# A change to a kernel

A Trainium2 kernel in Tile for eight cores. Each change is traced through the code before it is run; then its result is given, and at the end why.

## The reference

~~~python
import jax, jax.numpy as jnp
from jax import lax
import numpy as np
D_MODEL = 1024
BATCH = 1
SEQ = 1024
DEPTH = 1
CHUNK = 64
Q_BLOCK = 128
POOL_WIDTH = D_MODEL // 2
POOL_WINDOWS = (2, 4, 8, 16)
N_POOL_GROUPS = len(POOL_WINDOWS)
POOL_GROUP = POOL_WIDTH // N_POOL_GROUPS
SB_HEAD_DIM = 64
SB_HEADS = (D_MODEL // 2) // SB_HEAD_DIM
SB_WIDTH = SB_HEADS * SB_HEAD_DIM
IN_WIDTH = POOL_WIDTH + 3 * SB_WIDTH
N_BRANCHES = 2
D_FF = 4 * D_MODEL
RMS_EPS = 1e-6
kernel_name = "hybrid_pool_stickbreak_block"
def rmsnorm(x, gain):
    xf = x.astype(jnp.float32)
    y = xf * lax.rsqrt(jnp.mean(xf * xf, axis=-1, keepdims=True) + RMS_EPS)
    return (y * gain.astype(jnp.float32)).astype(x.dtype)
def multiscale_pool(u, w_pool_mix, pool_scale):
    S = u.shape[1]
    uf = u.astype(jnp.float32)
    cs = jnp.concatenate([jnp.zeros_like(uf[:, :1]), jnp.cumsum(uf, axis=1)], axis=1)
    hi = jnp.arange(S) + 1
    outs = []
    for g, w in enumerate(POOL_WINDOWS):
        c0, c1 = g * POOL_GROUP, (g + 1) * POOL_GROUP
        lo = jnp.maximum(hi - w, 0)
        csg = cs[:, :, c0:c1]
        win_sum = csg[:, hi] - csg[:, lo]
        count = (hi - lo).astype(jnp.float32)[None, :, None]
        pooled = win_sum / count - uf[:, :, c0:c1]
        outs.append(jnp.einsum('bsc,cd->bsd', pooled.astype(u.dtype), w_pool_mix[g]))
    y = jnp.concatenate(outs, axis=-1)
    return y * pool_scale
def stick_breaking_attention(q, k, v):
    S = q.shape[2]
    scale = SB_HEAD_DIM ** -0.5
    outs = []
    for blk in range(S // Q_BLOCK):
        t0, t1 = blk * Q_BLOCK, (blk + 1) * Q_BLOCK
        qb, kb, vb = q[:, :, t0:t1], k[:, :, :t1], v[:, :, :t1]
        z = jnp.einsum('bhqd,bhkd->bhqk', qb, kb).astype(jnp.float32) * scale
        mask = jnp.arange(t1)[None, :] < jnp.arange(t0, t1)[:, None]
        log_1mb = jnp.where(mask, jax.nn.log_sigmoid(-z), 0.0)
        tail = lax.cumsum(log_1mb, axis=3, reverse=True) - log_1mb
        attn = jnp.where(mask, jnp.exp(jax.nn.log_sigmoid(z) + tail), 0.0)
        outs.append(jnp.einsum('bhqk,bhkd->bhqd', attn.astype(vb.dtype), vb))
    return jnp.concatenate(outs, axis=2)
def setup_float32(seed: int = 0) -> dict:
    key = jax.random.key(0)
    ks = jax.random.split(key, 20)
    f32 = jnp.float32
    nrm = lambda k, shape, fan_in: jax.random.normal(k, shape, f32) * (fan_in ** -0.5)
    gain = lambda k, n: 1.0 + 0.02 * jax.random.normal(k, (n,), f32)
    return {
        "x": jax.random.normal(ks[0], (BATCH, SEQ, D_MODEL), f32),
        "g_pre_mix": gain(ks[1], D_MODEL),
        "w_in": nrm(ks[2], (D_MODEL, IN_WIDTH), D_MODEL),
        "w_pool_mix": nrm(ks[3], (N_POOL_GROUPS, POOL_GROUP, POOL_GROUP), POOL_GROUP),
        "pool_scale": gain(ks[4], POOL_WIDTH),
        "w_br_pool": nrm(ks[5], (POOL_WIDTH, D_MODEL), POOL_WIDTH),
        "w_br_sb": nrm(ks[6], (SB_WIDTH, D_MODEL), SB_WIDTH),
        "w_gate": nrm(ks[7], (D_MODEL, N_BRANCHES * D_MODEL), D_MODEL),
        "b_gate": 0.01 * jax.random.normal(ks[8], (N_BRANCHES * D_MODEL,), f32),
        "w_out": nrm(ks[9], (D_MODEL, D_MODEL), D_MODEL),
        "g_post_mix": gain(ks[10], D_MODEL),
        "g_pre_mlp": gain(ks[11], D_MODEL),
        "w_up": nrm(ks[12], (D_MODEL, D_FF), D_MODEL),
        "w_down": nrm(ks[13], (D_FF, D_MODEL), D_FF),
        "g_post_mlp": gain(ks[14], D_MODEL),
    }
def reference_float32(x, g_pre_mix, w_in, w_pool_mix, pool_scale, w_br_pool, w_br_sb,
              w_gate, b_gate, w_out, g_post_mix, g_pre_mlp, w_up, w_down, g_post_mlp):
    B, S, _ = x.shape
    for _layer in range(DEPTH):
        h = rmsnorm(x, g_pre_mix)
        proj = jnp.einsum('bsd,de->bse', h, w_in)
        u_pool = proj[..., :POOL_WIDTH]
        qkv = proj[..., POOL_WIDTH:].reshape(B, S, 3, SB_HEADS, SB_HEAD_DIM)
        q, k, v = (jnp.transpose(qkv[:, :, i], (0, 2, 1, 3)) for i in range(3))
        y_pool = jnp.einsum('bsc,cd->bsd', multiscale_pool(u_pool, w_pool_mix, pool_scale), w_br_pool)
        o_sb = stick_breaking_attention(q, k, v)
        o_sb = jnp.transpose(o_sb, (0, 2, 1, 3)).reshape(B, S, SB_WIDTH)
        y_sb = jnp.einsum('bsc,cd->bsd', o_sb, w_br_sb)
        gates = jax.nn.sigmoid(jnp.einsum('bsd,de->bse', h, w_gate) + b_gate)
        merged = gates[..., :D_MODEL] * y_pool + gates[..., D_MODEL:] * y_sb
        mix = jnp.einsum('bsd,de->bse', merged, w_out)
        x = x + rmsnorm(mix, g_post_mix)
        h2 = rmsnorm(x, g_pre_mlp)
        a = jnp.square(jax.nn.relu(jnp.einsum('bsd,df->bsf', h2, w_up)))
        ff = jnp.einsum('bsf,fd->bsd', a, w_down)
        x = x + rmsnorm(ff, g_post_mlp)
    return x
_drawn_inputs = setup_float32
def setup_float32(seed=0):
    import zlib
    import numpy as np
    out = dict(_drawn_inputs(seed))
    spreads = {}
    factors = {'g_pre_mix': 3.071,
     'pool_scale': 13.29,
     'b_gate': 23.428,
     'g_post_mix': 10.557,
     'g_pre_mlp': 37.414,
     'g_post_mlp': 60.537}
    for name, (base, spread) in spreads.items():
        noise = np.random.default_rng([zlib.crc32(name.encode()), seed]).standard_normal(out[name].shape)
        drawn = base * np.exp(spread * noise) if base else spread * noise
        out[name] = __import__('jax').numpy.asarray(drawn.astype(out[name].dtype))
    for name, factor in factors.items():
        out[name] = (out[name] * factor).astype(out[name].dtype)
    return out
def setup_inputs():
    return {k: jnp.asarray(v).astype(jnp.bfloat16) for k, v in setup_float32(0).items()}
def reference(**inputs):
    out = reference_float32(**{k: v.astype(jnp.float32) for k, v in inputs.items()})
    return jax.tree.map(lambda v: v.astype(jnp.bfloat16), out)
~~~

## The kernel

This version passes the check below.

~~~python
import functools
import ml_dtypes
import numpy as np
from concourse import bass, mybir
from concourse.libnrt import (
    TRN2_NUM_CORES_PER_NODE,
    PhysicalAddress,
    get_dma_mask_from_physical,
    logical_to_physical_core_id,
)
from concourse.kernels.custom_comms.operand import DstId, remote_transfer
BF = mybir.dt.bfloat16
FH = mybir.dt.float16
F32 = mybir.dt.float32
FR = mybir.dt.float32r
ACT = mybir.ActivationFunctionType
ALU = mybir.AluOpType
GROUPS = [list(range(8))]
NODE = TRN2_NUM_CORES_PER_NODE
EPS = 1e-6
WINDOWS = (2, 4, 8, 16)
def input_shard_spec():
    return {
        "w_up": (None, "hbm"),
        "w_down": ("hbm", None),
    }
@functools.cache
def _phys(node_id_4):
    return [logical_to_physical_core_id(lg, node_id_4, trn_type="TRN2") for lg in range(NODE)]
def _peers(arm):
    lg = arm.logical
    base = lg - lg % 8
    return _phys(arm.node_id_4)[base:base + 8], lg % 8
def _pick(mask, n, taken):
    es = [e for e in range(16) if (mask & ~taken) >> e & 1][:n]
    assert len(es) == n
    return sum(1 << e for e in es)
@functools.cache
def _spread(me, peers):
    masks = {p: get_dma_mask_from_physical(me, p) for p in peers}
    cross = 0xFFFF
    for m in masks.values():
        cross &= m
    out, taken = {}, 0
    for p in sorted(peers, key=lambda p: bin(masks[p]).count("1")):
        m = masks[p]
        if bin(m).count("1") == 16:
            m = m & ~cross
        out[p] = _pick(m, 2, taken)
        taken |= out[p]
    return out
@functools.cache
def _pair_plan(node_id_4):
    phys_of = [logical_to_physical_core_id(lg, node_id_4, trn_type="TRN2") for lg in range(NODE)]
    out = {}
    for lg, ps in enumerate(phys_of):
        pd = phys_of[lg ^ 1]
        out[ps] = (pd, get_dma_mask_from_physical(ps, pd))
    return out
def _bands():
    t = np.arange(128)
    d = t[None, :] - t[:, None]
    tab = np.zeros((8, 128, 3, 128), np.float32)
    for c in range(8):
        w = WINDOWS[c // 2]
        eye = (d == 0).astype(np.float32)
        near = ((d >= 0) & (d < w)).astype(np.float32)
        tab[c, :, 0] = near / w - eye
        tab[c, :, 1] = ((d + 128 < w) & (d + 128 >= 0)) / w
        tab[c, :, 2] = near / np.minimum(t + 1, w)[None, :] - eye
    return tab.astype(np.float16)
def kernel(tc, ins, outs):
    nc = tc.nc
    x2 = ins["x"][0]
    out = outs[0][0]
    eye = np.eye(128)
    ki, qi = np.arange(128)[:, None], np.arange(128)[None, :]
    c_id16 = nc.inline_tensor(eye.astype(np.float16), name="c_id16")
    cb = np.stack([eye, np.where(ki < qi, 0.0, -1e30)], 1).astype(ml_dtypes.bfloat16)
    c_b = nc.inline_tensor(np.ascontiguousarray(cb), name="c_b")
    tri = np.stack([-(ki >= qi).astype(np.float32), -np.ones((128, 128), np.float32)], 1)
    c_tri = nc.inline_tensor(np.ascontiguousarray(tri), name="c_tri")
    c_band = nc.inline_tensor(_bands(), name="c_band")
    sp = nc.sync.partition_id()
    POOL = [mybir.EngineType.Pool]
    with (
        tc.sbuf_pool(name="const", bufs=1) as cp,
        tc.sbuf_pool(name="wts", bufs=1) as wp,
        tc.sbuf_pool(name="work", bufs=1) as wk,
        tc.sbuf_pool(name="rg", bufs=1) as rg,
        tc.tile_pool(name="psA", bufs=4, space=bass.MemoryType.PSUM) as psA,
        tc.tile_pool(name="psG", bufs=2, space=bass.MemoryType.PSUM) as psG,
        tc.tile_pool(name="psT", bufs=2, space=bass.MemoryType.PSUM) as psT,
    ):
        class Region:
            def __init__(self, base, size):
                self.base, self.size, self.at, self.tags = base, size, base, {}
            def tile(self, shape, dt, name, tag=None, bufs=1):
                n = int(np.prod(shape[1:])) * (2 if dt in (BF, FH) else 4)
                n = (n + 31) // 32 * 32
                if tag in self.tags:
                    off = self.tags[tag]
                else:
                    off = self.at
                    self.at += n * bufs
                    assert self.at <= self.base + self.size, (name, self.at - self.base, self.size)
                    if tag:
                        self.tags[tag] = off
                kw = dict(tag=tag) if tag else {}
                return rg.tile(list(shape), dt, name=name, offset=off, bufs=bufs, **kw)
            def again(self):
                return Region(self.base, self.size)
        KB = 1024
        early = Region(0, 48 * KB)
        attn = Region(48 * KB, 40 * KB)
        gate = Region(88 * KB, 32 * KB)
        def ps(dt=F32, shape=(128, 512)):
            return psA.tile(list(shape), dt, name="ps", tag="ps")
        def pg_(dt=F32, shape=(128, 512)):
            return psG.tile(list(shape), dt, name="pg", tag="pg")
        def psacc(dt=F32, shape=(128, 512)):
            return psT.tile(list(shape), dt, name="acc", tag="acc")
        cbt = cp.tile([128, 2, 128], BF, name="cbt")
        nc.scalar.dma_start(out=cbt[:], in_=c_b[:, :, :])
        idb, mask = cbt[:, 0, :], cbt[:, 1, :]
        xb = []
        wraw = early.tile([128, 8, 256], BF, name="wraw")
        for r in range(8):
            t = early.tile([128, 1024], BF, name=f"xb{r}")
            nc.sync.dma_start(out=t[:], in_=x2[r * 128:(r + 1) * 128, :])
            xb.append(t)
            if r == 3:
                for i in range(4):
                    off = sp * 64 + (0 if i == 3 else 512 * (i + 1))
                    nc.sync.dma_start(
                        out=wraw[:, :, i * 64:(i + 1) * 64],
                        in_=ins["w_in"][:, bass.ds(off, 64)].rearrange("(k p) c -> p k c", p=128),
                    )
                gpre = cp.tile([128, 8], BF, name="gpre")
                nc.scalar.dma_start(out=gpre[:], in_=ins["g_pre_mix"][:].rearrange("(k p) -> p k", p=128))
        xo = wk.tile([128, 1024], BF, name="xo")
        nc.sync.dma_start(out=xo[:], in_=x2[bass.ds(sp * 128, 128), :])
        id16 = cp.tile([128, 128], FH, name="id16")
        nc.scalar.dma_start(out=id16[:], in_=c_id16[:, :])
        trit = cp.tile([128, 2, 128], FR, name="trit")
        nc.scalar.dma_start(out=trit[:].bitcast(F32), in_=c_tri[:, :, :])
        band = cp.tile([128, 3, 128], FH, name="band")
        nc.sync.dma_start(out=band[:], in_=c_band[bass.ds(sp, 1)].rearrange("o p a b -> p (o a) b"))
        wg = gate.tile([128, 8, 2048], BF, name="wg")
        for i in range(4):
            nc.sync.dma_start(
                out=wg[:, :, i * 512:(i + 1) * 512],
                in_=ins["w_gate"][:, i * 512:(i + 1) * 512].rearrange("(k p) c -> p k c", p=128),
            )
        bg = cp.tile([128, 16], BF, name="bg")
        nc.sync.dma_start(out=bg[:], in_=ins["b_gate"][:].rearrange("(m p) -> p m", p=128))
        wmix = wp.tile([128, 4, 128], BF, name="wmix")
        nc.sync.dma_start(out=wmix[:], in_=ins["w_pool_mix"][:, :, :].rearrange("g p d -> p g d"))
        psc = cp.tile([128, 4], BF, name="psc")
        nc.sync.dma_start(out=psc[:], in_=ins["pool_scale"][:].rearrange("(g p) -> p g", p=128))
        wbp = wp.tile([128, 4, 1024], BF, name="wbp")
        nc.sync.dma_start(out=wbp[:], in_=ins["w_br_pool"][:, :].rearrange("(g p) d -> p g d", p=128))
        wbs = wp.tile([128, 4, 1024], BF, name="wbs")
        nc.sync.dma_start(out=wbs[:], in_=ins["w_br_sb"][:, :].rearrange("(g p) d -> p g d", p=128))
        wo = wp.tile([128, 8, 1024], BF, name="wo")
        nc.sync.dma_start(out=wo[:], in_=ins["w_out"][:, :].rearrange("(k p) d -> p k d", p=128))
        gpm = cp.tile([128, 1024], BF, name="gpm")
        nc.sync.dma_start(out=gpm[:], in_=ins["g_post_mix"][:].partition_broadcast(128))
        gpl = cp.tile([128, 8], BF, name="gpl")
        nc.sync.dma_start(out=gpl[:], in_=ins["g_pre_mlp"][:].rearrange("(k p) -> p k", p=128))
        gpo = cp.tile([128, 1024], BF, name="gpo")
        nc.sync.dma_start(out=gpo[:], in_=ins["g_post_mlp"][:].partition_broadcast(128))
        qT = wk.tile([128, 1024], FH, name="qT")
        kT = wk.tile([128, 1024], FH, name="kT")
        nc.gpsimd.memset(qT[64:128, :], 0.0)
        nc.gpsimd.memset(kT[64:128, :], 0.0)
        nhalf = cp.tile([128, 8], F32, name="nhalf")
        nc.gpsimd.memset(nhalf[:], -0.5)
        ones = cp.tile([128, 128], FH, name="ones")
        nc.gpsimd.memset(ones[:], 1.0)
        epsc = cp.tile([128, 2], F32, name="epsc")
        nc.gpsimd.memset(epsc[:, 0:1], EPS)
        nc.gpsimd.memset(epsc[:, 1:2], float(np.log(0.5)))
        def pool_rsqrt(ss, r, m, scale, w):
            nc.gpsimd.tensor_scalar(out=m, in0=ss, scalar1=scale, scalar2=EPS, op0=ALU.mult, op1=ALU.add)
            nc.gpsimd.tensor_tensor(out=r, in0=m, in1=nhalf[:, 0:w], op=ALU.pow)
        def exchange(dst, body, total, sem=0):
            with tc.collective(replica_groups=GROUPS, shared_outs=[dst], sems=2) as cc:
                passed = cc.remote_sem_update_broadcast(cc.sems[1]).ins
                for arm in tc.SwitchCoreId(POOL, n=2 * NODE):
                    body(cc, arm)
                if total is not None:
                    cc.wait_inc(cc.sems[0], total, acquire=[dst])
                cc.wait_inc(cc.sems[1], passed.remote_sem_inc(), acquire=[dst])
        def all_to_all(dst, src):
            def body(cc, arm):
                peers, me = _peers(arm)
                eng = _spread(int(arm) % NODE, tuple(peers))
                lo = 64 * (me % 2)
                cc.remote_dma_fused([
                    remote_transfer(dst_ids=[DstId(rid=arm.pa.rid, pnc=PhysicalAddress.from_phys(p).pnc)],
                                    dma_engine_mask=eng[p], remote_sem=cc.sems[0].sem,
                                    src=src[:, s, :], dst=dst[lo:lo + 64, me // 2, :])
                    for s, p in enumerate(peers)
                ])
            exchange(dst[:], body, 16)
        def pair_send(dst, src):
            def body(cc, arm):
                pd, msk = _pair_plan(arm.node_id_4)[int(arm) % NODE]
                assert msk == 0xFFFF
                cc.remote_dma_fused([
                    remote_transfer(dst_ids=[DstId(rid=arm.pa.rid, pnc=PhysicalAddress.from_phys(pd).pnc)],
                                    dma_engine_mask=msk, remote_sem=cc.sems[0].sem, src=src, dst=dst)
                ])
            exchange(dst, body, 16)
        gpre32 = cp.tile([128, 8], F32, name="gpre32")
        nc.gpsimd.tensor_copy(out=gpre32[:], in_=gpre[:])
        wi = early.tile([128, 8, 256], FH, name="wi")
        for k in range(8):
            nc.gpsimd.tensor_scalar(out=wi[:, k, :], in0=wraw[:, k, :], scalar1=gpre32[:, k:k + 1], scalar2=None, op0=ALU.mult)
        hT = early.tile([128, 8, 1024], BF, name="hT")
        ssx = cp.tile([128, 8], F32, name="ssx")
        msx = cp.tile([128, 8], F32, name="msx")
        rsx = cp.tile([128, 8], F32, name="rsx")
        rb = attn.tile([128, 1024], F32, name="rb")
        vu = wk.tile([128, 8, 128], FH, name="vu")
        op = wk.tile([128, 8, 128], FH, name="op")
        def squares(r, eng):
            junk = early.tile([128, 1024], BF, name="junk", tag="junk", bufs=2)
            src = xb[r] if r < 8 else xo
            dst = ssx[:, r:r + 1] if r < 8 else sso[:]
            if eng == "a":
                nc.scalar.activation(out=junk[:], in_=src[:], func=ACT.Square, accum_out=dst)
            else:
                nc.vector.scalar_tensor_tensor(out=junk[:], in0=src[:], scalar=1.0, in1=src[:], op0=ALU.mult, op1=ALU.mult, accum_out=dst)
        def flip(r):
            pt = pg_(BF, (128, 8, 128))
            for k in range(8):
                nc.tensor.transpose(pt[:, k, :], xb[r][:, k * 128:(k + 1) * 128], idb)
            nc.vector.tensor_copy(out=hT[:, :, r * 128:(r + 1) * 128], in_=pt[:])
        for h in range(2):
            hs = slice(h * 512, (h + 1) * 512)
            for r in range(4 * h, 4 * h + 4):
                flip(r)
                squares(r, "v" if r in (2, 6) else "a")
            r4 = slice(4 * h, 4 * h + 4)
            pool_rsqrt(ssx[:, r4], rsx[:, r4], msx[:, r4], 1.0 / 1024, 4)
            pq = ps()
            for k in range(8):
                nc.tensor.matmul(pq[:], lhsT=wi[:, k, 0:128], rhs=hT[:, k, hs], start=(k == 0), stop=(k == 7))
            dg = early.tile([128, 4, 128], FH, name="dg", tag="dg", bufs=2)
            for r in range(4):
                nc.vector.tensor_scalar(out=dg[:, r, :], in0=id16[:], scalar1=rsx[:, 4 * h + r:4 * h + r + 1], scalar2=None, op0=ALU.mult)
            prb = ps()
            nc.tensor.matmul(prb[:], lhsT=ones[:], rhs=dg[:].rearrange("p a b -> p (a b)"), start=True, stop=True)
            nc.scalar.copy(out=rb[:, hs], in_=prb[:])
            nc.vector.scalar_tensor_tensor(out=qT[0:64, hs], in0=pq[0:64, :], scalar=0.125, in1=rb[0:64, hs], op0=ALU.mult, op1=ALU.mult)
            nc.vector.tensor_tensor(out=kT[0:64, hs], in0=pq[64:128, :], in1=rb[64:128, hs], op=ALU.mult)
            pv = ps(F32, (128, 4, 128))
            for r in range(4):
                rr = 4 * h + r
                for k in range(8):
                    nc.tensor.matmul(pv[:, r, :], lhsT=hT[:, k, rr * 128:(rr + 1) * 128], rhs=wi[:, k, 128:256], start=(k == 0), stop=(k == 7))
            nc.vector.tensor_tensor(out=vu[:, r4, :], in0=pv[:], in1=rsx[:, r4].unsqueeze(2).to_broadcast([128, 4, 128]), op=ALU.mult)
        for h in range(2):
            pp = ps(F32, (128, 4, 128))
            for r in range(4):
                b = 4 * h + r
                nc.tensor.matmul(pp[:, r, :], lhsT=vu[:, b, :], rhs=band[:, 2 if b == 0 else 0, :], start=True, stop=(b == 0))
                if b:
                    nc.tensor.matmul(pp[:, r, :], lhsT=vu[:, b - 1, :], rhs=band[:, 1, :], start=False, stop=True)
            nc.vector.tensor_copy(out=op[64:128, 4 * h:4 * h + 4, :], in_=pp[64:128])
        poR = wk.tile([128, 4, 128], FH, name="poR")
        all_to_all(poR, op[64:128])
        sso = cp.tile([128, 1], F32, name="sso")
        mso = cp.tile([128, 1], F32, name="mso")
        rso = cp.tile([128, 1], F32, name="rso")
        squares(8, "v")
        pool_rsqrt(sso[:], rso[:], mso[:], 1.0 / 1024, 1)
        hn = early.tile([128, 1024], FH, name="hn")
        nc.gpsimd.tensor_scalar(out=hn[:], in0=xo[:], scalar1=rso[:], scalar2=None, op0=ALU.mult)
        hTo = wk.tile([128, 8, 128], FH, name="hTo")
        pt = pg_(FH, (128, 8, 128))
        for k in range(8):
            nc.tensor.transpose(pt[:, k, :], hn[:, k * 128:(k + 1) * 128], id16[:])
        nc.vector.tensor_tensor(out=hTo[:], in0=pt[:], in1=gpre32[:].unsqueeze(2).to_broadcast([128, 8, 128]), op=ALU.mult)
        def zmat(pz, j, q0, n, diag, last):
            nc.tensor.matmul(pz[:, 0:n], lhsT=kT[:, j * 128:(j + 1) * 128], rhs=qT[:, q0:q0 + n], start=True, stop=False if (diag or not last) else True, skip_group_check=True)
            if diag:
                nc.tensor.matmul(pz[:, 0:128], lhsT=idb, rhs=mask, start=False, stop=last, skip_group_check=True)
        blocks = []
        for h in range(2):
            for j in range(4 * h + 3, -1, -1):
                q0 = max(128 * j, 512 * h)
                blocks.append((h, j, q0, 512 * (h + 1) - q0, j >= 4 * h))
        L, S = {}, {}
        for h, j, q0, n, diag in blocks:
            pz = ps()
            zmat(pz, j, q0, n, diag, True)
            lp = attn.tile([128, n], FR, name=f"L{h}_{j}")
            nc.scalar.activation(out=lp[:], in_=pz[:, 0:n], func=ACT.Softplus)
            L[h, j] = lp
            if j > 0:
                fresh = 128 if diag else 0
                if n == fresh:
                    S[h, j] = lp
                    continue
                s = attn.tile([128, n], FR, name=f"S{h}_{j}")
                if fresh:
                    nc.vector.tensor_copy(out=s[:, 0:128], in_=lp[:, 0:128].bitcast(F32))
                prev = S[h, j + 1]
                nc.vector.tensor_tensor(out=s[:, fresh:n], in0=lp[:, fresh:n].bitcast(F32), in1=prev[:, :].bitcast(F32), op=ALU.add)
                S[h, j] = s
        for h in range(2):
            po = psacc()
            nj = 4 * h + 4
            for j in range(nj):
                q0 = max(128 * j, 512 * h)
                n = 512 * (h + 1) - q0
                diag = j >= 4 * h
                pz = ps()
                zmat(pz, j, q0, n, diag, False)
                lastblk = j == nj - 1
                nc.tensor.matmul(pz[:, 0:n], lhsT=trit[:, 0, :], rhs=L[h, j][:], start=False, stop=lastblk, skip_group_check=True)
                if not lastblk:
                    fresh = 128 if diag else 0
                    nc.tensor.matmul(pz[:, fresh:n], lhsT=trit[:, 1, :], rhs=S[h, j + 1][:], start=False, stop=True, skip_group_check=True)
                at = attn.tile([128, 512], FH, name="at", tag="at", bufs=4)
                nc.scalar.activation(out=at[:, 0:n], in_=pz[:, 0:n], func=ACT.Exp)
                c0 = q0 - 512 * h
                nc.tensor.matmul(po[:, c0:512], lhsT=vu[:, j, :], rhs=at[:, 0:n], start=(j == 0), stop=lastblk, skip_group_check=True)
            nc.vector.tensor_copy(out=op[0:64, 4 * h:4 * h + 4, :], in_=po[0:64, :].rearrange("p (a b) -> p a b", a=4))
        oR = wk.tile([128, 4, 128], FH, name="oR")
        all_to_all(oR, op[0:64])
        bg32 = cp.tile([128, 16], F32, name="bg32")
        nc.gpsimd.tensor_copy(out=bg32[:], in_=bg[:])
        psc32 = cp.tile([128, 4], F32, name="psc32")
        nc.gpsimd.tensor_copy(out=psc32[:], in_=psc[:])
        gpl32 = cp.tile([128, 8], F32, name="gpl32")
        nc.gpsimd.tensor_copy(out=gpl32[:], in_=gpl[:])
        tg = wk.tile([128, 16, 128], F32, name="tg")
        for c in range(4):
            sl = slice(c * 4, (c + 1) * 4)
            pg = pg_(F32, (128, 4, 128))
            for m in range(4):
                mm = c * 4 + m
                for k in range(8):
                    nc.tensor.matmul(pg[:, m, :], lhsT=wg[:, k, mm * 128:(mm + 1) * 128], rhs=hTo[:, k, :], start=(k == 0), stop=(k == 7))
            nc.vector.tensor_tensor(out=tg[:, sl, :], in0=pg[:], in1=bg32[:, sl].unsqueeze(2).to_broadcast([128, 4, 128]), op=ALU.add)
            tanh = nc.scalar.activation(out=tg[:, sl, :], in_=tg[:, sl, :], func=ACT.Tanh, scale=0.5)
        early2 = early.again()
        gate2 = gate.again()
        attn2 = attn.again()
        wu = early2.tile([128, 8, 2048], FH, name="wu")
        for i in range(4):
            nc.sync.dma_start(
                out=wu[:, 2 * i:2 * i + 2, :].bitcast(BF),
                in_=ins["w_up"][i * 256:(i + 1) * 256, :].rearrange("(k p) c -> p k c", p=128),
            )
        wd = attn2.tile([128, 16, 1024], BF, name="wd")
        for i in range(4):
            nc.sync.dma_start(
                out=wd[:, i * 4:(i + 1) * 4, :],
                in_=ins["w_down"][i * 512:(i + 1) * 512, :].rearrange("(k p) c -> p k c", p=128),
            )
        pm = pg_(F32, (128, 4, 128))
        for g in range(4):
            nc.tensor.matmul(pm[:, g, :], lhsT=wmix[:, g, :], rhs=poR[:, g, :], start=True, stop=True)
        ym = wk.tile([128, 4, 128], FH, name="ym")
        nc.vector.tensor_tensor(out=ym[:], in0=pm[:], in1=psc32[:].unsqueeze(2).to_broadcast([128, 4, 128]), op=ALU.mult)
        mp = wk.tile([128, 8, 128], F32, name="mp")
        for c in range(2):
            py = pg_(F32, (128, 4, 128))
            for m in range(4):
                mm = c * 4 + m
                for g in range(4):
                    nc.tensor.matmul(py[:, m, :], lhsT=wbp[:, g, mm * 128:(mm + 1) * 128], rhs=ym[:, g, :], start=(g == 0), stop=(g == 3))
            sl = slice(c * 4, (c + 1) * 4)
            nc.vector.scalar_tensor_tensor(out=mp[:, sl, :], in0=tg[:, sl, :], scalar=1.0, in1=py[:], op0=ALU.add, op1=ALU.mult)
        mT = wk.tile([128, 8, 128], FH, name="mT")
        ms = early2.tile([128, 8, 128], F32, name="ms")
        for c in range(2):
            py = ps(F32, (128, 4, 128))
            for m in range(4):
                mm = c * 4 + m
                for g in range(4):
                    nc.tensor.matmul(py[:, m, :], lhsT=wbs[:, g, mm * 128:(mm + 1) * 128], rhs=oR[:, g, :], start=(g == 0), stop=(g == 3))
            sl = slice(c * 4, (c + 1) * 4)
            nc.vector.scalar_tensor_tensor(out=ms[:, sl, :], in0=tg[:, 8 + c * 4:8 + (c + 1) * 4, :], scalar=1.0, in1=py[:], op0=ALU.add, op1=ALU.mult)
            nc.vector.tensor_tensor(out=mT[:, sl, :], in0=ms[:, sl, :], in1=mp[:, sl, :], op=ALU.add)
        pmx = [psacc(), psacc()]
        for n in range(2):
            for m in range(8):
                nc.tensor.matmul(pmx[n][:], lhsT=mT[:, m, :], rhs=wo[:, m, n * 512:(n + 1) * 512], start=(m == 0), stop=(m == 7))
        stat = cp.tile([128, 16], F32, name="stat")
        def sq(i, p):
            jk = gate2.tile([128, 512], F32, name="jk", tag="jk", bufs=2)
            nc.scalar.activation(out=jk[:], in_=p, func=ACT.Square, accum_out=stat[:, i:i + 1])
        tm = gate2.tile([128, 1024], F32, name="tm")
        x1h = gate2.tile([128, 1024], FH, name="x1h")
        x1 = gate2.tile([128, 1024], F32, name="x1")
        for n in range(2):
            sl = slice(n * 512, (n + 1) * 512)
            sq(n, pmx[n][:])
            nc.vector.tensor_tensor(out=tm[:, sl], in0=pmx[n][:], in1=gpm[:, sl], op=ALU.mult)
        nc.vector.tensor_tensor(out=stat[:, 2:3], in0=stat[:, 0:1], in1=stat[:, 1:2], op=ALU.add)
        nc.scalar.activation(out=stat[:, 3:4], in_=stat[:, 2:3], func=ACT.Ln, scale=0.25 / 1024, bias=epsc[:, 0:1])
        nc.scalar.activation(out=stat[:, 4:5], in_=stat[:, 3:4], func=ACT.Exp, scale=-0.5, bias=epsc[:, 1:2])
        h2T = gate2.tile([128, 8, 128], FH, name="h2T")
        for n in range(2):
            sl = slice(n * 512, (n + 1) * 512)
            nc.vector.scalar_tensor_tensor(out=x1h[:, sl], in0=tm[:, sl], scalar=stat[:, 4:5], in1=xo[:, sl], op0=ALU.mult, op1=ALU.add)
            pt = pg_(FH, (128, 4, 128))
            for k in range(4):
                nc.tensor.transpose(pt[:, k, :], x1h[:, (4 * n + k) * 128:(4 * n + k + 1) * 128], id16[:])
            if n == 0:
                nc.scalar.copy(out=h2T[:, 0:4, :], in_=pt[:])
            else:
                nc.vector.tensor_copy(out=h2T[:, 4:8, :], in_=pt[:])
        h2P = gate2.tile([128, 8, 128], FH, name="h2P")
        pair_send(h2P[:], h2T[:])
        for n in range(2):
            sl = slice(n * 512, (n + 1) * 512)
            nc.vector.scalar_tensor_tensor(out=x1[:, sl], in0=tm[:, sl], scalar=stat[:, 4:5], in1=xo[:, sl], op0=ALU.mult, op1=ALU.add)
            sq(5 + n, x1[:, sl])
        nc.vector.tensor_tensor(out=stat[:, 7:8], in0=stat[:, 5:6], in1=stat[:, 6:7], op=ALU.add)
        nc.scalar.activation(out=stat[:, 8:9], in_=stat[:, 7:8], func=ACT.Ln, scale=1.0 / 1024, bias=epsc[:, 0:1])
        nc.scalar.activation(out=stat[:, 9:10], in_=stat[:, 8:9], func=ACT.Exp, scale=-2.0)
        nc.vector.tensor_scalar(out=stat[:, 9:10], in0=stat[:, 9:10], scalar1=1.0 / 1024, scalar2=None, op0=ALU.mult)
        nc.vector.tensor_scalar(out=stat[:, 10:11], in0=stat[:, 8:9], scalar1=-1.0, scalar2=None, op0=ALU.mult)
        for k in range(8):
            nc.vector.tensor_scalar(out=wu[:, k, :], in0=wu[:, k, :].bitcast(BF), scalar1=gpl32[:, k:k + 1], scalar2=None, op0=ALU.mult)
        aT = gate2.tile([128, 2, 16, 128], BF, name="aT")
        for w, src in ((0, h2T), (1, h2P)):
            for c in range(4):
                pa_ = ps(F32, (128, 4, 128))
                for m in range(4):
                    mm = c * 4 + m
                    for k in range(8):
                        nc.tensor.matmul(pa_[:, m, :], lhsT=wu[:, k, mm * 128:(mm + 1) * 128], rhs=src[:, k, :], start=(k == 0), stop=(k == 7))
                ar = early2.tile([128, 4, 128], F32, name="ar", tag="ar", bufs=2)
                nc.scalar.activation(out=ar[:], in_=pa_[:], func=ACT.Relu)
                nc.vector.tensor_tensor(out=aT[:, w, c * 4:(c + 1) * 4, :], in0=ar[:], in1=ar[:], op=ALU.mult)
        snd = early2.tile([128, 1024], F32, name="snd")
        rcv = attn2.tile([128, 1024], F32, name="rcv")
        ff = wk.tile([128, 1024], F32, name="ff")
        t2 = wk.tile([128, 1024], F32, name="t2")
        for w in (1, 0):
            for n in range(2):
                sl = slice(n * 512, (n + 1) * 512)
                p = psacc()
                for m in range(16):
                    nc.tensor.matmul(p[:], lhsT=aT[:, w, m, :], rhs=wd[:, m, sl], start=(m == 0), stop=(m == 15))
                if w == 1:
                    nc.vector.tensor_copy(out=snd[:, sl], in_=p[:])
                else:
                    nc.vector.tensor_tensor(out=ff[:, sl], in0=p[:], in1=rcv[:, sl], op=ALU.add)
                    sq(11 + n, ff[:, sl])
                    nc.vector.tensor_tensor(out=t2[:, sl], in0=ff[:, sl], in1=gpo[:, sl], op=ALU.mult)
            if w == 1:
                pair_send(rcv[:], snd[:])
        nc.vector.tensor_tensor(out=stat[:, 13:14], in0=stat[:, 11:12], in1=stat[:, 12:13], op=ALU.add)
        nc.scalar.activation(out=stat[:, 14:15], in_=stat[:, 13:14], func=ACT.Ln, scale=stat[:, 9:10], bias=epsc[:, 0:1])
        nc.scalar.activation(out=stat[:, 15:16], in_=stat[:, 14:15], func=ACT.Exp, scale=-0.5, bias=stat[:, 10:11])
        every = early.again().tile([128, 8, 1024], BF, name="every")
        res = wk.tile([128, 1024], BF, name="res")
        for n in range(2):
            sl = slice(n * 512, (n + 1) * 512)
            nc.vector.scalar_tensor_tensor(out=res[:, sl], in0=t2[:, sl], scalar=stat[:, 15:16], in1=x1[:, sl], op0=ALU.mult, op1=ALU.add)
        with tc.collective(replica_groups=GROUPS, shared_outs=[every[:]], sems=1) as cc:
            inc = cc.remote_dma_broadcast_einops(every[:], res[:], remote_sem=cc.sems[0], repeat="R p f -> S p R f")
            cc.wait_inc(cc.sems[0], inc, acquire=[every[:]])
        nc.sync.dma_start(out=out.rearrange("(r p) f -> p r f", p=128), in_=every[:])
~~~

## The check

Each version is built for the chip and then run in the instruction-level simulator with its race detector on. The run must end, and the outputs must be finite and agree with the reference within bounds. A version can fail by a data race, a semaphore race, a deadlock, NaN or inf, wrong values, a read of memory that it has not written, or a refusal by the build. The simulator fills memory that was never written with NaN and refuses most reads of bytes that still belong to an earlier tile. Tile gives a tile its slot at its first write; tiles of one tag take their slots in the order in which the code first writes them, while other ready work may be reordered; a deadlock over slots is found when the kernel is built. The race detector takes semaphore waits and drains, with what follows from them, as order. Queue order serves between TensorE's matmuls and transposes, except in the row-tile case below; on another engine it does not order a compute instruction's write after an earlier compute instruction's read, whatever the distance. It also counts as data races, when nothing orders them, two engines on one PSUM bank and 32-partition quadrant, reads included; two matmuls from different row tiles of one tiling mode into one bank and quadrant; and two Pool instructions in which different Q7 cores both read or both write the same 16 partitions, the cores being counted from each operand's start partition. A wait on an engine's compute instruction covers its earlier compute instructions. Most reads of SBUF or PSUM bytes last written under another tensor's name are refused, padding included.

## Change 1, to the kernel above

~~~diff
--- before.py
+++ after.py
@@ -123,51 +123,59 @@
         cbt = cp.tile([128, 2, 128], BF, name="cbt")
         nc.scalar.dma_start(out=cbt[:], in_=c_b[:, :, :])
         idb, mask = cbt[:, 0, :], cbt[:, 1, :]
+        gpre = cp.tile([128, 8], BF, name="gpre")
+        nc.scalar.dma_start(out=gpre[:], in_=ins["g_pre_mix"][:].rearrange("(k p) -> p k", p=128))
+        id16 = cp.tile([128, 128], FH, name="id16")
+        nc.scalar.dma_start(out=id16[:], in_=c_id16[:, :])
         xb = []
         wraw = early.tile([128, 8, 256], BF, name="wraw")
         for r in range(8):
             t = early.tile([128, 1024], BF, name=f"xb{r}")
             nc.sync.dma_start(out=t[:], in_=x2[r * 128:(r + 1) * 128, :])
             xb.append(t)
-            if r == 3:
+            if r == 1:
                 for i in range(4):
                     off = sp * 64 + (0 if i == 3 else 512 * (i + 1))
                     nc.sync.dma_start(
                         out=wraw[:, :, i * 64:(i + 1) * 64],
                         in_=ins["w_in"][:, bass.ds(off, 64)].rearrange("(k p) c -> p k c", p=128),
                     )
-                gpre = cp.tile([128, 8], BF, name="gpre")
-                nc.scalar.dma_start(out=gpre[:], in_=ins["g_pre_mix"][:].rearrange("(k p) -> p k", p=128))
         xo = wk.tile([128, 1024], BF, name="xo")
         nc.sync.dma_start(out=xo[:], in_=x2[bass.ds(sp * 128, 128), :])
-        id16 = cp.tile([128, 128], FH, name="id16")
-        nc.scalar.dma_start(out=id16[:], in_=c_id16[:, :])
         trit = cp.tile([128, 2, 128], FR, name="trit")
-        nc.scalar.dma_start(out=trit[:].bitcast(F32), in_=c_tri[:, :, :])
+        nc.sync.dma_start(out=trit[:].bitcast(F32), in_=c_tri[:, :, :])
         band = cp.tile([128, 3, 128], FH, name="band")
         nc.sync.dma_start(out=band[:], in_=c_band[bass.ds(sp, 1)].rearrange("o p a b -> p (o a) b"))
-        wg = gate.tile([128, 8, 2048], BF, name="wg")
-        for i in range(4):
-            nc.sync.dma_start(
-                out=wg[:, :, i * 512:(i + 1) * 512],
-                in_=ins["w_gate"][:, i * 512:(i + 1) * 512].rearrange("(k p) c -> p k c", p=128),
-            )
         bg = cp.tile([128, 16], BF, name="bg")
         nc.sync.dma_start(out=bg[:], in_=ins["b_gate"][:].rearrange("(m p) -> p m", p=128))
+        psc = cp.tile([128, 4], BF, name="psc")
+        nc.sync.dma_start(out=psc[:], in_=ins["pool_scale"][:].rearrange("(g p) -> p g", p=128))
+        gpl = cp.tile([128, 8], BF, name="gpl")
+        nc.sync.dma_start(out=gpl[:], in_=ins["g_pre_mlp"][:].rearrange("(k p) -> p k", p=128))
+        wg = gate.tile([128, 8, 2048], BF, name="wg")
+        for i in range(8):
+            nc.sync.dma_start(
+                out=wg[:, :, i * 256:(i + 1) * 256],
+                in_=ins["w_gate"][:, i * 256:(i + 1) * 256].rearrange("(k p) c -> p k c", p=128),
+            )
         wmix = wp.tile([128, 4, 128], BF, name="wmix")
         nc.sync.dma_start(out=wmix[:], in_=ins["w_pool_mix"][:, :, :].rearrange("g p d -> p g d"))
-        psc = cp.tile([128, 4], BF, name="psc")
-        nc.sync.dma_start(out=psc[:], in_=ins["pool_scale"][:].rearrange("(g p) -> p g", p=128))
+        def rows(tile, src, n, per):
+            out_ = []
+            for i in range(0, n, per):
+                d = nc.sync.dma_start(
+                    out=tile[:, i:i + per, :], in_=src[i * 128:(i + per) * 128, :].rearrange("(k p) c -> p k c", p=128)
+                )
+                out_.append(d)
+            return out_
         wbp = wp.tile([128, 4, 1024], BF, name="wbp")
-        nc.sync.dma_start(out=wbp[:], in_=ins["w_br_pool"][:, :].rearrange("(g p) d -> p g d", p=128))
+        rows(wbp, ins["w_br_pool"], 4, 2)
         wbs = wp.tile([128, 4, 1024], BF, name="wbs")
-        nc.sync.dma_start(out=wbs[:], in_=ins["w_br_sb"][:, :].rearrange("(g p) d -> p g d", p=128))
+        rows(wbs, ins["w_br_sb"], 4, 2)
         wo = wp.tile([128, 8, 1024], BF, name="wo")
-        nc.sync.dma_start(out=wo[:], in_=ins["w_out"][:, :].rearrange("(k p) d -> p k d", p=128))
+        rows(wo, ins["w_out"], 8, 2)
         gpm = cp.tile([128, 1024], BF, name="gpm")
         nc.sync.dma_start(out=gpm[:], in_=ins["g_post_mix"][:].partition_broadcast(128))
-        gpl = cp.tile([128, 8], BF, name="gpl")
-        nc.sync.dma_start(out=gpl[:], in_=ins["g_pre_mlp"][:].rearrange("(k p) -> p k", p=128))
         gpo = cp.tile([128, 1024], BF, name="gpo")
         nc.sync.dma_start(out=gpo[:], in_=ins["g_post_mlp"][:].partition_broadcast(128))
         qT = wk.tile([128, 1024], FH, name="qT")
@@ -215,9 +223,13 @@
             exchange(dst, body, 16)
         gpre32 = cp.tile([128, 8], F32, name="gpre32")
         nc.gpsimd.tensor_copy(out=gpre32[:], in_=gpre[:])
+        bg32 = cp.tile([128, 16], F32, name="bg32")
+        psc32 = cp.tile([128, 4], F32, name="psc32")
+        gpl32 = cp.tile([128, 8], F32, name="gpl32")
+        nc.scalar.preload_act_table_set("softplus")
         wi = early.tile([128, 8, 256], FH, name="wi")
         for k in range(8):
-            nc.gpsimd.tensor_scalar(out=wi[:, k, :], in0=wraw[:, k, :], scalar1=gpre32[:, k:k + 1], scalar2=None, op0=ALU.mult)
+            nc.vector.tensor_scalar(out=wi[:, k, :], in0=wraw[:, k, :], scalar1=gpre32[:, k:k + 1], scalar2=None, op0=ALU.mult)
         hT = early.tile([128, 8, 1024], BF, name="hT")
         ssx = cp.tile([128, 8], F32, name="ssx")
         msx = cp.tile([128, 8], F32, name="msx")
@@ -238,30 +250,34 @@
             for k in range(8):
                 nc.tensor.transpose(pt[:, k, :], xb[r][:, k * 128:(k + 1) * 128], idb)
             nc.vector.tensor_copy(out=hT[:, :, r * 128:(r + 1) * 128], in_=pt[:])
-        for h in range(2):
-            hs = slice(h * 512, (h + 1) * 512)
-            for r in range(4 * h, 4 * h + 4):
-                flip(r)
-                squares(r, "v" if r in (2, 6) else "a")
-            r4 = slice(4 * h, 4 * h + 4)
-            pool_rsqrt(ssx[:, r4], rsx[:, r4], msx[:, r4], 1.0 / 1024, 4)
-            pq = ps()
+        def project(g):
+            cs, r2 = slice(g * 256, (g + 1) * 256), slice(2 * g, 2 * g + 2)
+            pool_rsqrt(ssx[:, r2], rsx[:, r2], msx[:, r2], 1.0 / 1024, 2)
+            pq = ps(F32, (128, 256))
             for k in range(8):
-                nc.tensor.matmul(pq[:], lhsT=wi[:, k, 0:128], rhs=hT[:, k, hs], start=(k == 0), stop=(k == 7))
-            dg = early.tile([128, 4, 128], FH, name="dg", tag="dg", bufs=2)
-            for r in range(4):
-                nc.vector.tensor_scalar(out=dg[:, r, :], in0=id16[:], scalar1=rsx[:, 4 * h + r:4 * h + r + 1], scalar2=None, op0=ALU.mult)
-            prb = ps()
+                nc.tensor.matmul(pq[:], lhsT=wi[:, k, 0:128], rhs=hT[:, k, cs], start=(k == 0), stop=(k == 7))
+            dg = early.tile([128, 2, 128], FH, name="dg", tag="dg", bufs=2)
+            for r in range(2):
+                nc.vector.tensor_scalar(out=dg[:, r, :], in0=id16[:], scalar1=rsx[:, 2 * g + r:2 * g + r + 1], scalar2=None, op0=ALU.mult)
+            prb = ps(F32, (128, 256))
             nc.tensor.matmul(prb[:], lhsT=ones[:], rhs=dg[:].rearrange("p a b -> p (a b)"), start=True, stop=True)
-            nc.scalar.copy(out=rb[:, hs], in_=prb[:])
-            nc.vector.scalar_tensor_tensor(out=qT[0:64, hs], in0=pq[0:64, :], scalar=0.125, in1=rb[0:64, hs], op0=ALU.mult, op1=ALU.mult)
-            nc.vector.tensor_tensor(out=kT[0:64, hs], in0=pq[64:128, :], in1=rb[64:128, hs], op=ALU.mult)
-            pv = ps(F32, (128, 4, 128))
-            for r in range(4):
-                rr = 4 * h + r
+            nc.scalar.copy(out=rb[:, cs], in_=prb[:])
+            nc.vector.scalar_tensor_tensor(out=qT[0:64, cs], in0=pq[0:64, :], scalar=0.125, in1=rb[0:64, cs], op0=ALU.mult, op1=ALU.mult)
+            nc.vector.tensor_tensor(out=kT[0:64, cs], in0=pq[64:128, :], in1=rb[64:128, cs], op=ALU.mult)
+            pv = ps(F32, (128, 2, 128))
+            for r in range(2):
+                rr = 2 * g + r
                 for k in range(8):
                     nc.tensor.matmul(pv[:, r, :], lhsT=hT[:, k, rr * 128:(rr + 1) * 128], rhs=wi[:, k, 128:256], start=(k == 0), stop=(k == 7))
-            nc.vector.tensor_tensor(out=vu[:, r4, :], in0=pv[:], in1=rsx[:, r4].unsqueeze(2).to_broadcast([128, 4, 128]), op=ALU.mult)
+            nc.vector.tensor_tensor(out=vu[:, r2, :], in0=pv[:], in1=rsx[:, r2].unsqueeze(2).to_broadcast([128, 2, 128]), op=ALU.mult)
+        for g in range(4):
+            for r in (2 * g, 2 * g + 1):
+                flip(r)
+                squares(r, "a")
+            project(g)
+        nc.gpsimd.tensor_copy(out=bg32[:], in_=bg[:])
+        nc.gpsimd.tensor_copy(out=psc32[:], in_=psc[:])
+        nc.gpsimd.tensor_copy(out=gpl32[:], in_=gpl[:])
         for h in range(2):
             pp = ps(F32, (128, 4, 128))
             for r in range(4):
@@ -275,10 +291,10 @@
         sso = cp.tile([128, 1], F32, name="sso")
         mso = cp.tile([128, 1], F32, name="mso")
         rso = cp.tile([128, 1], F32, name="rso")
-        squares(8, "v")
+        squares(8, "a")
         pool_rsqrt(sso[:], rso[:], mso[:], 1.0 / 1024, 1)
         hn = early.tile([128, 1024], FH, name="hn")
-        nc.gpsimd.tensor_scalar(out=hn[:], in0=xo[:], scalar1=rso[:], scalar2=None, op0=ALU.mult)
+        nc.vector.tensor_scalar(out=hn[:], in0=xo[:], scalar1=rso[:], scalar2=None, op0=ALU.mult)
         hTo = wk.tile([128, 8, 128], FH, name="hTo")
         pt = pg_(FH, (128, 8, 128))
         for k in range(8):
@@ -332,12 +348,6 @@
             nc.vector.tensor_copy(out=op[0:64, 4 * h:4 * h + 4, :], in_=po[0:64, :].rearrange("p (a b) -> p a b", a=4))
         oR = wk.tile([128, 4, 128], FH, name="oR")
         all_to_all(oR, op[0:64])
-        bg32 = cp.tile([128, 16], F32, name="bg32")
-        nc.gpsimd.tensor_copy(out=bg32[:], in_=bg[:])
-        psc32 = cp.tile([128, 4], F32, name="psc32")
-        nc.gpsimd.tensor_copy(out=psc32[:], in_=psc[:])
-        gpl32 = cp.tile([128, 8], F32, name="gpl32")
-        nc.gpsimd.tensor_copy(out=gpl32[:], in_=gpl[:])
         tg = wk.tile([128, 16, 128], F32, name="tg")
         for c in range(4):
             sl = slice(c * 4, (c + 1) * 4)
@@ -348,21 +358,22 @@
                     nc.tensor.matmul(pg[:, m, :], lhsT=wg[:, k, mm * 128:(mm + 1) * 128], rhs=hTo[:, k, :], start=(k == 0), stop=(k == 7))
             nc.vector.tensor_tensor(out=tg[:, sl, :], in0=pg[:], in1=bg32[:, sl].unsqueeze(2).to_broadcast([128, 4, 128]), op=ALU.add)
             tanh = nc.scalar.activation(out=tg[:, sl, :], in_=tg[:, sl, :], func=ACT.Tanh, scale=0.5)
+        order = mybir.DependencyInfo(mybir.DependencyClass.NoSync, mybir.DependencyReason.DATA)
+        table = nc.scalar.preload_act_table_set("natural_log_exp_and_others")
+        tc.add_manual_dep(table.ins, tanh.ins.name, order, reason="after the last tanh")
         early2 = early.again()
         gate2 = gate.again()
         attn2 = attn.again()
+        arrived = cp.tile([1, 1], FH, name="arrived")
+        gatekeeper = nc.gpsimd.tensor_copy(out=arrived[:], in_=oR[0:1, 0, 0:1])
         wu = early2.tile([128, 8, 2048], FH, name="wu")
-        for i in range(4):
-            nc.sync.dma_start(
-                out=wu[:, 2 * i:2 * i + 2, :].bitcast(BF),
-                in_=ins["w_up"][i * 256:(i + 1) * 256, :].rearrange("(k p) c -> p k c", p=128),
-            )
         wd = attn2.tile([128, 16, 1024], BF, name="wd")
-        for i in range(4):
-            nc.sync.dma_start(
-                out=wd[:, i * 4:(i + 1) * 4, :],
-                in_=ins["w_down"][i * 512:(i + 1) * 512, :].rearrange("(k p) c -> p k c", p=128),
-            )
+        held = []
+        for i in range(8):
+            held.append(nc.sync.dma_start(out=wu[:, i, :].bitcast(BF), in_=ins["w_up"][i * 128:(i + 1) * 128, :]))
+        held += rows(wd, ins["w_down"], 16, 2)
+        for d in held:
+            tc.add_manual_dep(d.ins, gatekeeper.ins.name, mybir.DependencyInfo(mybir.DependencyClass.Sync, mybir.DependencyReason.DATA), reason="after the exchange")
         pm = pg_(F32, (128, 4, 128))
         for g in range(4):
             nc.tensor.matmul(pm[:, g, :], lhsT=wmix[:, g, :], rhs=poR[:, g, :], start=True, stop=True)
@@ -395,28 +406,27 @@
         stat = cp.tile([128, 16], F32, name="stat")
         def sq(i, p):
             jk = gate2.tile([128, 512], F32, name="jk", tag="jk", bufs=2)
-            nc.scalar.activation(out=jk[:], in_=p, func=ACT.Square, accum_out=stat[:, i:i + 1])
-        tm = gate2.tile([128, 1024], F32, name="tm")
-        x1h = gate2.tile([128, 1024], FH, name="x1h")
+            a = nc.scalar.activation(out=jk[:], in_=p, func=ACT.Square, accum_out=stat[:, i:i + 1])
+            tc.add_manual_dep(a.ins, table.ins.name, order, reason="table first")
+        tm = gate2.tile([128, 1024], FH, name="tm")
         x1 = gate2.tile([128, 1024], F32, name="x1")
+        h2T = gate2.tile([128, 8, 128], FH, name="h2T")
+        dgs = gate2.tile([128, 128], FH, name="dgs")
         for n in range(2):
             sl = slice(n * 512, (n + 1) * 512)
             sq(n, pmx[n][:])
             nc.vector.tensor_tensor(out=tm[:, sl], in0=pmx[n][:], in1=gpm[:, sl], op=ALU.mult)
+        hps = [pg_(F32, (128, 4, 128)) for n in range(2)]
+        for k in range(8):
+            nc.tensor.matmul(hps[k // 4][:, k % 4, :], lhsT=xo[:, k * 128:(k + 1) * 128], rhs=idb, start=(k % 4 == 0), stop=False, skip_group_check=True)
         nc.vector.tensor_tensor(out=stat[:, 2:3], in0=stat[:, 0:1], in1=stat[:, 1:2], op=ALU.add)
         nc.scalar.activation(out=stat[:, 3:4], in_=stat[:, 2:3], func=ACT.Ln, scale=0.25 / 1024, bias=epsc[:, 0:1])
         nc.scalar.activation(out=stat[:, 4:5], in_=stat[:, 3:4], func=ACT.Exp, scale=-0.5, bias=epsc[:, 1:2])
-        h2T = gate2.tile([128, 8, 128], FH, name="h2T")
-        for n in range(2):
-            sl = slice(n * 512, (n + 1) * 512)
-            nc.vector.scalar_tensor_tensor(out=x1h[:, sl], in0=tm[:, sl], scalar=stat[:, 4:5], in1=xo[:, sl], op0=ALU.mult, op1=ALU.add)
-            pt = pg_(FH, (128, 4, 128))
-            for k in range(4):
-                nc.tensor.transpose(pt[:, k, :], x1h[:, (4 * n + k) * 128:(4 * n + k + 1) * 128], id16[:])
-            if n == 0:
-                nc.scalar.copy(out=h2T[:, 0:4, :], in_=pt[:])
-            else:
-                nc.vector.tensor_copy(out=h2T[:, 4:8, :], in_=pt[:])
+        nc.vector.tensor_scalar(out=dgs[:], in0=id16[:], scalar1=stat[:, 4:5], scalar2=None, op0=ALU.mult)
+        for k in range(8):
+            nc.tensor.matmul(hps[k // 4][:, k % 4, :], lhsT=tm[:, k * 128:(k + 1) * 128], rhs=dgs[:], start=False, stop=(k % 4 == 3), skip_group_check=True)
+        nc.scalar.copy(out=h2T[:, 0:4, :], in_=hps[0][:])
+        nc.vector.tensor_copy(out=h2T[:, 4:8, :], in_=hps[1][:])
         h2P = gate2.tile([128, 8, 128], FH, name="h2P")
         pair_send(h2P[:], h2T[:])
         for n in range(2):
@@ -443,8 +453,11 @@
                 nc.vector.tensor_tensor(out=aT[:, w, c * 4:(c + 1) * 4, :], in0=ar[:], in1=ar[:], op=ALU.mult)
         snd = early2.tile([128, 1024], F32, name="snd")
         rcv = attn2.tile([128, 1024], F32, name="rcv")
-        ff = wk.tile([128, 1024], F32, name="ff")
-        t2 = wk.tile([128, 1024], F32, name="t2")
+        ff = gate2.tile([128, 1024], F32, name="ff")
+        halves = [wk.tile([128, 8, 512], BF, name=f"half{n}") for n in range(2)]
+        for h in halves:
+            nc.gpsimd.memset(h[:], 0.0)
+        t2 = gate2.tile([128, 1024], F32, name="t2")
         for w in (1, 0):
             for n in range(2):
                 sl = slice(n * 512, (n + 1) * 512)
@@ -462,12 +475,27 @@
         nc.vector.tensor_tensor(out=stat[:, 13:14], in0=stat[:, 11:12], in1=stat[:, 12:13], op=ALU.add)
         nc.scalar.activation(out=stat[:, 14:15], in_=stat[:, 13:14], func=ACT.Ln, scale=stat[:, 9:10], bias=epsc[:, 0:1])
         nc.scalar.activation(out=stat[:, 15:16], in_=stat[:, 14:15], func=ACT.Exp, scale=-0.5, bias=stat[:, 10:11])
-        every = early.again().tile([128, 8, 1024], BF, name="every")
         res = wk.tile([128, 1024], BF, name="res")
         for n in range(2):
             sl = slice(n * 512, (n + 1) * 512)
             nc.vector.scalar_tensor_tensor(out=res[:, sl], in0=t2[:, sl], scalar=stat[:, 15:16], in1=x1[:, sl], op0=ALU.mult, op1=ALU.add)
-        with tc.collective(replica_groups=GROUPS, shared_outs=[every[:]], sems=1) as cc:
-            inc = cc.remote_dma_broadcast_einops(every[:], res[:], remote_sem=cc.sems[0], repeat="R p f -> S p R f")
-            cc.wait_inc(cc.sems[0], inc, acquire=[every[:]])
-        nc.sync.dma_start(out=out.rearrange("(r p) f -> p r f", p=128), in_=every[:])
+        with tc.collective(replica_groups=GROUPS, shared_outs=[h[:] for h in halves], sems=3) as cc:
+            passed = cc.remote_sem_update_broadcast(cc.sems[2]).ins
+            for n in range(2):
+                for arm in tc.SwitchCoreId(POOL, n=2 * NODE):
+                    peers, me = _peers(arm)
+                    if me:
+                        cc.remote_dma_fused([
+                            remote_transfer(dst_ids=[DstId(rid=arm.pa.rid, pnc=PhysicalAddress.from_phys(peers[0]).pnc)],
+                                            dma_engine_mask=get_dma_mask_from_physical(peers[me], peers[0]), remote_sem=cc.sems[n].sem,
+                                            src=res[:, n * 512:(n + 1) * 512], dst=halves[n][:, me, :])
+                        ])
+                    else:
+                        got = sum(bin(get_dma_mask_from_physical(p, peers[0])).count("1") for p in peers[1:])
+                        cc.wait_inc(cc.sems[n], got, acquire=[halves[n][:]])
+            cc.wait_inc(cc.sems[2], passed.remote_sem_inc(), acquire=[h[:] for h in halves])
+        view = out.rearrange("(r p) f -> p r f", p=128)
+        nc.scalar.dma_start(out=out[0:128, :], in_=res[:])
+        for n in range(2):
+            sl = slice(n * 512, (n + 1) * 512)
+            nc.sync.dma_start(out=view[:, 1:8, sl], in_=halves[n][:, 1:8, :])
~~~

### Trace

1. Hunks in order.
 - Loads: `gpre` and `id16` move first; `wraw` loads at `r == 1`; `trit` moves to SP; `wg` in eight pieces; `rows` splits `wbp`, `wbs`, `wo`.
 - `bg32`, `psc32`, `gpl32` are declared early; an activation table is preloaded; `wi` is scaled on Vector.
 - The two 512-column projection passes become four 256-column `project(g)` passes (tags "ps", "pg", `dg`).
 - `squares(8, "a")`; `hn` on Vector; the three casts follow the projections.
 - A second table preload, `arrived`/`gatekeeper`, and manual edges on the `wu` and `wd` loads.
 - `tm` becomes FH and `x1h` goes; h2T is built in `hps` by accumulation, with `dgs`.
 - `ff` and `t2` move to `gate2`; `halves` are added in `wk` with memsets.
 - The final broadcast becomes a gather into core 0, then three output DMAs.

2. Loads. `wg` piece 0 is columns 0:256, piece 7 is 1792:2048, so all 2048 are covered. `rows(wo, ..., 8, 2)` runs i = 0, 2, 4, 6 and each piece has 256 rows, viewed [128, 2, 1024]. `rows(wd, ..., 16, 2)` ends with rows 1792:2048. `wu[:, i, :]` takes rows 128i..128i+127 with 2048 local columns, the same mapping as before. Every byte is written.

3. Projection. g=0: `cs` 0:256, `r2` 0:2; g=2: 512:768 and 4:6; g=3: 768:1024 and 6:8. Does each pass need a later flip? hT columns of g come from flips 2g and 2g+1, both emitted before `project(g)`. `nhalf[:, 0:2]` matches the [128, 2] statistics. `pq`, `prb`, `pv` are three "ps" tiles of four slots, each consumed within the pass. In `pv` the eight-matmul group of r=0 ends before r=1's start clears the bank's bits; data remains. The `vu` broadcast is [128, 2, 128]. Closed.

4. Operands on new engines. Vector reads `wraw` in BF with an F32 [128, 1] scalar, writing FH in SBUF: legal. `hn` is alike. Both read scalars from Pool, an edge tracked through the tiles. `bg32` is first read by the gate addition, after its cast in the code; `psc32` and `gpl32` likewise.

5. Region space. early: 4 (`wraw`) + 16 (`xb`) + 4 (`wi`) + 16 (`hT`) + 4 (`junk`) + 1 (`dg`) + 2 (`hn`) = 47 KiB of 48. gate2: `jk` 4, `tm` 2, `x1` 4, `h2T` 2, `dgs` 0.25, `h2P` 2, `aT` 8, `ff` 4, `t2` 4 = 30.25 KiB of 32. early2: 32 + 4 + 4 + 4 = 44. attn2: 32 + 4 = 36 of 40. The asserts hold.

6. Whole SBUF, in bytes. `rg` spans 122880. `wp`: 1024 + 8192 + 8192 + 16384 = 33792. `wk`: five 2048 tiles (xo, qT, kT, vu, op) 10240, poR 1024, hTo 2048, oR 1024, tg 8192, ym 1024, mp 4096, mT 2048, halves 16384, res 2048 = 48128. `cp` padded to 32: cbt 512, gpre 32, id16 256, trit 1024, band 768, bg/psc/gpl 96, gpm and gpo 4096, nhalf 32, ones 256, epsc 32, gpre32 32, bg32 64, psc32 32, gpl32 32, ssx/msx/rsx 96, sso/mso/rso 96, stat 64, arrived 32 = 7552. The sum is 212352. The Trainium skill's SBUF page gives about 208 KiB usable, 212992. It fits with a few hundred bytes to spare, provided nothing unseen takes more.

7. Can the manual edges close a cycle? `table` follows the last `tanh`, and each `sq` follows `table`, all on ScalarE. The tanh inputs need `wg`, `hTo`, `bg32`, never `sq`. The held loads wait for `gatekeeper`, a Pool read of `oR[0:1, 0, 0:1]` after the second exchange; that exchange needs `op`, from attention, and no weight of the MLP. No cycle. `oR` at partition 0 was filled by the exchange, acquired before this read.

8. Table names "softplus" and "natural_log_exp_and_others": the second is named in the Trainium skill's ScalarE page; for the first the printed lines do not show the builder's list.

9. `hps` banks. k=0 has start=True and clears tile 0's bits over four quadrants; k=1..3 use start=False on clear bits in disjoint columns, so they overwrite. k=4 does the same for tile 1. The second loop, start=False, meets set bits and adds. The Trainium skill's PSUM page allows exactly this form: one `first_mm` on the first matmul in the bank. The first product is xo_k transposed, BF with BF; the second is tm_k transposed times diag(stat4), FH with FH. Sum is x + rsqrt·tm, transposed, as before. The two "pg" slots were last used by `py`, whose readers feed mT, so both free up.

10. Does FH overflow `tm`? With pool_scale near 13 and g_pre_mix near 3, y_pool is of order 40, doubled mix near 50 to 100, times gain 10.6 gives about 1000, tails several thousand, below 65504. `dgs` is of order 1e-2. Rounding stays near 5e-4.

11. `scalar.copy` reads hps[0] and Vector reads hps[1]: different banks. TensorE's last write to each is a tracked edge.

12. Gather. For me = 3 a core sends `res[:, n*512:...]` to `halves[n][:, 3, :]` on peers[0], with get_dma_mask(peers[3], peers[0]). Core 0 waits for the sum of those bit counts over p = 1..7. Does one engine give one increment? Passing code: 8 × 2 engines = 16 and one 16-engine send = 16, so yes. The wait needs the total, so no partial set satisfies it. n=0 and n=1 use sems[0] and sems[1]; sems[2] carries `passed`. On cores 1..7 nobody increments sems[0] or sems[1] and nobody waits.

13. Could a remote write precede core 0's memset? `halves` are `shared_outs`, and the memsets are earlier tracked writers, under the same readiness protocol as poR, which peers also write. On cores 1..7 halves hold zeros, so the SP output reads are of written bytes. On core 0 planes 1:8 are waited for in the arm; the later `sems[2]` wait on Pool follows it and acquires both halves.

14. Output. Core 0 writes rows 0:128 from `res`, and view[:, 1:8] from halves, [128, 7, 512] both; disjoint rows. Cores 1..7 put their own `res` at rows 0:128 and zeros elsewhere, where the former broadcast completed every core. Does the check compare those copies? The printed lines do not say; the memsets are consistent with only core 0's copy counting.

15. The wait inside one arm of the core switch, on a count kept by the collective, is also not settled by printed lines; the core 0 arm is the first with a wait.

16. Forecast: no certain fault was found. The riskiest new access is the read of `halves` on core 0, closed by `cc.wait_inc(cc.sems[n], got, acquire=[halves[n][:]])`. The residual risks are outputs of cores 1..7 and the margin of a few hundred bytes. A pass is expected.

Verdict before the run: it passes the check (chance of passing: 69 in 100).

### Result

The version passed the check.

## Why change 1 passed

A near version gave wrong values:

~~~text
AssertionError: relative error 9.912267e-02 > 2e-2
assert 0.09912266796669 < 0.02
~~~

From that version to this one:

~~~diff
--- before.py
+++ after.py
@@ -419,5 +419,5 @@
         hps = [pg_(F32, (128, 4, 128)) for n in range(2)]
         for k in range(8):
-            nc.tensor.matmul(hps[k // 4][:, k % 4, :], lhsT=xo[:, k * 128:(k + 1) * 128], rhs=idb, start=True, stop=False, skip_group_check=True)
+            nc.tensor.matmul(hps[k // 4][:, k % 4, :], lhsT=xo[:, k * 128:(k + 1) * 128], rhs=idb, start=(k % 4 == 0), stop=False, skip_group_check=True)
         nc.vector.tensor_tensor(out=stat[:, 2:3], in0=stat[:, 0:1], in1=stat[:, 1:2], op=ALU.add)
         nc.scalar.activation(out=stat[:, 3:4], in_=stat[:, 2:3], func=ACT.Ln, scale=0.25 / 1024, bias=epsc[:, 0:1])
@@ -425,5 +425,5 @@
         nc.vector.tensor_scalar(out=dgs[:], in0=id16[:], scalar1=stat[:, 4:5], scalar2=None, op0=ALU.mult)
         for k in range(8):
-            nc.tensor.matmul(hps[k // 4][:, k % 4, :], lhsT=tm[:, k * 128:(k + 1) * 128], rhs=dgs[:], start=False, stop=True, skip_group_check=True)
+            nc.tensor.matmul(hps[k // 4][:, k % 4, :], lhsT=tm[:, k * 128:(k + 1) * 128], rhs=dgs[:], start=False, stop=(k % 4 == 3), skip_group_check=True)
         nc.scalar.copy(out=h2T[:, 0:4, :], in_=hps[0][:])
         nc.vector.tensor_copy(out=h2T[:, 4:8, :], in_=hps[1][:])
~~~

`hps` packs four 128-column slices into each 2 KiB bank and builds each slice in two stages that are far apart: first `xo` through `idb`, later `tm` through `dgs`. The Trainium skill's PSUM page states the deciding rule. A matmul with `first_mm` clears the written-bits of the whole bank over the quadrants it writes. One without it adds where the bit is set and overwrites where it is clear.

In this version `start=(k % 4 == 0)` is true only for k = 0 and k = 4, the first matmul in each bank. The other six meet clear bits, overwrite and set their own. The second loop, with `start=False`, then adds in all eight slices.

The near version had `start=True` for every k. After k = 3 only slice 3 of bank 0 kept its bits, and after k = 7 only slice 3 of bank 1. The second loop therefore overwrote slices 0, 1 and 2 of each tile. Six of the eight slices of `h2T` lost x, and the feed-forward input was wrong. `x1` is computed separately with `xo` as an input, so the residual stayed right. That likely explains a finite error of 9.912267e-02 rather than a larger one. The changed `stop` flag likely plays no part, since the skill page says `last_mm` has no observable effect. No run separates the two edits.

On a chip. No chip run of this version is shown, and a pass in the simulator leaves that open.

The trace in hindsight. Step 9 decided it: it names the single start per bank and the additions that depend on it, which is the difference the near run isolates.

Step 12 is false in "nobody increments sems[0] or sems[1] and nobody waits": the join pads the cores without a wait up to the largest total, and reads of `halves` after the join wait for that count. Step 13 is false in "planes 1:8 are waited for in the arm" and in "the later `sems[2]` wait on Pool follows it": `cc.wait_inc` executes nothing by default, inside an arm too, and the count holds later accesses of the acquired buffers, here the output DMAs that read `halves` after the join.

The pass settles step 8's table name "softplus", step 6's fit, step 10's guessed range for `tm`, and step 15's wait in one arm. It also settles that the check accepts the outputs described in step 14. The byte sums of steps 5 and 6 recount correctly.

To carry over. When a change leaves several accumulation groups open at once in one PSUM bank and quadrant, check that only the first matmul issued there carries `start=True`. Every later `start=False` must find its bits as intended.
